# A change to a kernel

A Trainium2 kernel in raw Bass. Each change is traced through the code before it is run; then its result is given, and at the end why.

## The inputs

From the reference program:

~~~python
D_MODEL = 1024
BATCH = 1
SEQ = 1024
DEPTH = 1
DEC_BATCH = 8
DEC_SEQ = 8
PAST_LEN = 4096
PAGE_SIZE = 128
N_META = 16
N_HEADS = 8
QK_NOPE = 64
QK_ROPE = 32
QK_HEAD = QK_NOPE + QK_ROPE
V_HEAD = D_MODEL // N_HEADS
Q_LORA = 3 * D_MODEL // 8
KV_LORA = D_MODEL // 4
POOL_WIDTH = D_MODEL // 2
POOL_WINDOWS = (2, 4, 8, 16)
POOL_GROUPS = len(POOL_WINDOWS)
POOL_GROUP_WIDTH = POOL_WIDTH // POOL_GROUPS
POOL_GROUP_OUT = D_MODEL // POOL_GROUPS
POOL_STATE = max(POOL_WINDOWS) - 1
D_FF = 4 * D_MODEL
ROPE_BASE = 10000.0
EPS = 1e-6
Q_BLOCK = 128
SCALE = QK_HEAD ** -0.5
IN_WIDTHS = (POOL_WIDTH, Q_LORA, KV_LORA, QK_ROPE, 2 * D_MODEL)
D_IN = sum(IN_WIDTHS)
IN_SPLITS = tuple(int(s) for s in np.cumsum(IN_WIDTHS)[:-1])
kernel_name = "hybrid_pool_mla_decoder_step"
_drawn_inputs = setup_inputs
def setup_inputs(seed: int = 0) -> dict:
    key = jax.random.key(seed)
    ks = jax.random.split(key, 26)
    n_pages = PAST_LEN // PAGE_SIZE
    n_used = DEC_BATCH * n_pages
    n_phys = n_used + n_used // 4
    f32 = jnp.float32
    def nrm(k, shape, scale):
        return jax.random.normal(k, shape, f32) * scale
    def gain(k, n):
        return 1.0 + 0.1 * jax.random.normal(k, (n,), f32)
    page_table = jax.random.permutation(ks[5], n_phys)[:n_used].reshape(DEC_BATCH, n_pages).astype(jnp.int32)
    return {
        "x_prompt": nrm(ks[0], (BATCH, SEQ, D_MODEL), 1.0),
        "x_sample": nrm(ks[1], (DEC_BATCH, DEC_SEQ, D_MODEL), 1.0),
        "cache_kv_latent": nrm(ks[2], (n_phys, PAGE_SIZE, KV_LORA), 1.0),
        "cache_k_rope": nrm(ks[3], (n_phys, PAGE_SIZE, QK_ROPE), 1.0),
        "state_pool": nrm(ks[4], (DEC_BATCH, POOL_STATE, POOL_WIDTH), 1.0),
        "page_table": page_table,
        "meta_tokens": nrm(ks[6], (N_META, D_MODEL), 1.0),
        "g_attn": gain(ks[7], D_MODEL),
        "w_in": nrm(ks[8], (D_MODEL, D_IN), D_MODEL ** -0.5),
        "g_q_lat": gain(ks[9], Q_LORA),
        "w_uq": nrm(ks[10], (Q_LORA, N_HEADS * QK_HEAD), Q_LORA ** -0.5),
        "g_kv_lat": gain(ks[11], KV_LORA),
        "g_qn_nope": gain(ks[12], QK_NOPE),
        "g_qn_rope": gain(ks[13], QK_ROPE // 2),
        "w_uk": nrm(ks[14], (KV_LORA, N_HEADS, QK_NOPE), KV_LORA ** -0.5),
        "g_kn_nope": gain(ks[15], QK_NOPE),
        "g_kn_rope": gain(ks[16], QK_ROPE // 2),
        "w_uv": nrm(ks[17], (KV_LORA, N_HEADS, V_HEAD), KV_LORA ** -0.5),
        "w_pool_map": nrm(ks[18], (POOL_GROUPS, POOL_GROUP_WIDTH, POOL_GROUP_OUT), POOL_GROUP_WIDTH ** -0.5),
        "pool_scale": gain(ks[19], D_MODEL),
        "w_o": nrm(ks[20], (D_MODEL, D_MODEL), D_MODEL ** -0.5),
        "g_mlp": gain(ks[21], D_MODEL),
        "w_ff1": nrm(ks[22], (D_MODEL, D_FF), D_MODEL ** -0.5),
        "w_ff2": nrm(ks[23], (D_FF, D_MODEL), D_FF ** -0.5),
    }
def setup_inputs(seed=0):
    import zlib
    import numpy as np
    out = dict(_drawn_inputs(seed))
    spreads = {}
    factors = {'cache_kv_latent': 4.093,
     'cache_k_rope': 7.526,
     'g_q_lat': 8.0,
     'g_qn_nope': 8.0,
     'g_qn_rope': 8.0,
     'g_kn_nope': 8.0,
     'g_kn_rope': 8.0}
    for name, (base, spread) in spreads.items():
        noise = np.random.default_rng([zlib.crc32(name.encode()), seed]).standard_normal(out[name].shape)
        drawn = base * np.exp(spread * noise) if base else spread * noise
        out[name] = __import__('jax').numpy.asarray(drawn.astype(out[name].dtype))
    for name, factor in factors.items():
        out[name] = (out[name] * factor).astype(out[name].dtype)
    return out
~~~

## The kernel

This version passes the check below. Parts that the changes do not touch are left out, as marked.

~~~python
from contextlib import ExitStack
import numpy as np
import concourse.bass as bass
from concourse import mybir
from concourse.alu_op_type import AluOpType as ALU
ACT = mybir.ActivationFunctionType
F32 = mybir.dt.float32
F32R = mybir.dt.float32r
I32 = mybir.dt.int32
AX = mybir.AxisListType
RMAX = bass.bass_isa.ReduceOp.max
P = 128
D = 1024
KD = D // P
# ... lines 15 to 28 left out
VH = 128
# ... lines 30 to 33 left out
GP = 4
# ... lines 35 to 71 left out
def three_pass(nc, out, lh, ll, rh, rl, first, last):
    nc.tensor.matmul(out, lh, rh, start=first, stop=False)
    nc.tensor.matmul(out, lh, rl, start=False, stop=False)
    return nc.tensor.matmul(out, ll, rh, start=False, stop=last)
def f32(ap):
    return ap.bitcast(F32)
def gate_chunks():
    cols = [P * g for g in range(4)]
    for j in range(KD):
        cols += [POOL + LAT + P * j, POOL + LAT + D + P * j]
    return cols
# ... lines 83 to 119 left out
def load_values(nc, A, T, E, p):
    cols = A["w_uv"].rearrange("(k p) h d -> p k (h d)", p=P)[:, :, 2 * VH * p:2 * VH * (p + 1)]
    nc.sync.dma_start(T["w_raw"][:], cols).then_inc(E["w_in"], 16)
def front(nc, A, C, ps, tiles, xh, xl, cTh, cTl, Q, G, y, block, T, E):
# ... lines 124 to 128 left out
    cols = gate_chunks()
    NCH = len(cols)
    with ExitStack() as ctx:
# ... lines 132 to 139 left out
        xn = early("fr_xn", [P, D])
        hsq = early("fr_hsq", [P, 2 * H * QK])
        x = early("fr_x", [P, 2, D])
# ... lines 143 to 195 left out
        def _(sp):
# ... lines 197 to 211 left out
            for c in range(2):
                sp.wait_ge(s["xnd"], N - (N - 1 + c) % 2)
                sp.dma_start(raw[:, c], w_all[:, :, cols[c]:cols[c] + P]).then_inc(mw_in[c], 16)
# ... lines 215 to 220 left out
            for c in range(2, NCH):
                sp.wait_ge(M["wl"], c - 1)
                sp.dma_start(raw[:, c % 2], w_all[:, :, cols[c]:cols[c] + P]).then_inc(mw_in[c % 2], 16)
# ... lines 224 to 235 left out
        def _(pool):
            pool.dma_start(C["g_attn"][:], row(A["g_attn"]).broadcast_to([P, D])).then_inc(gain_in, 16)
# ... lines 238 to 280 left out
        def _(act):
            def copy_qk(i):
                r, par = tiles[i][1], i % 2
# ... lines 284 to 289 left out
                for half in range(2):
                    nc.scalar.activation(qk[0:r, par, 0, 4 * half:4 * half + 4, :],
                                         ps[0:r, 4 + half, 0:4 * QK].rearrange("p (h d) -> p h d", d=QK),
                                         ACT.Copy).then_inc(s["qkc"], 1)
                nc.scalar.activation(qk[0:r, par, 1, :, 0:NOPE], ps[0:r, 6, :].rearrange("p (h d) -> p h d", d=NOPE),
                                     ACT.Copy).then_inc(s["qkc"], 1)
            def square_x(i):
# ... lines 297 to 299 left out
                nc.scalar.activation(junk[0:r, 0:D], x[0:r, i % 2, :], ACT.Square,
# ... lines 301 to 303 left out
            def square_qk(i):
                r, par = tiles[i][1], i % 2
# ... lines 306 to 308 left out
                nc.scalar.activation(hsq[0:r, :], qk[0:r, par].rearrange("p a h d -> p (a h d)"),
# ... lines 310 to 312 left out
            def copy_lat(i):
                r, bank = tiles[i][1], lat_bank(i)
                act.wait_ge(s["latp"], i + 1)
                wait_past(act, s["ropek"], i)
                nc.scalar.activation(lat[0:r, 0:QL], ps[0:r, bank, 0:QL], ACT.Copy).then_inc(s["latc"], 1)
                nc.scalar.activation(lat[0:r, QL:LAT], ps[0:r, bank + 1, 0:LAT - QL], ACT.Copy).then_inc(s["latc"], 1)
# ... lines 319 to 452 left out
        def _(dve):
# ... lines 454 to 463 left out
            def window(u, t, lo, out, g, shape):
                src, w, n = u, 1, shape
                cut = (lambda ap, a, b: ap[:, a:b]) if len(u.shape) == 2 else (lambda ap, a, b: ap[:, :, a:b])
                for s in range(g + 1):
                    dst = t[s % 2]
                    link(nc.vector.tensor_tensor(cut(dst, 2 * w - 1, n), cut(src, 2 * w - 1, n), cut(src, w - 1, n - w),
                                                 ALU.add))
# ... lines 471 to 473 left out
            def mean_x(i):
                r = tiles[i][1]
                dve.wait_ge(s["ssx"], i + 1)
                nc.vector.tensor_scalar(st[0:r, i, 1:2], st[0:r, i, 0:1], 1.0 / D, EPS, ALU.mult, ALU.add).then_inc(s["vx"], 1)
            def rotate(i):
                r, tt, par = tiles[i][1], tiles[i][2], i % 2
                cos, sin = rope_of(tt, r)
                dve.wait_ge(s["qkc"], 3 * i + 2)
                q_rope = qk[0:r, par, 0, :, NOPE:QK]
# ... lines 483 to 489 left out
                nc.vector.tensor_tensor(q_rope, rt[0:r, 0], rt[0:r, 1], ALU.add).then_inc(s["roped"], 1)
                nc.vector.tensor_copy(qk[0:r, par, 1, :, NOPE:QK], b32(ckr[0:r, i % 2, KV:KV + ROPE], ROPE)).then_inc(s["roped"], 1)
# ... lines 492 to 501 left out
            def scale_qk(i):
                r, par = tiles[i][1], i % 2
                S = lambda a, b: st[0:r, i, a:b]
                dve.wait_ge(s["sq"], i + 1)
                nc.vector.tensor_reduce(S(16, 32), hsq[0:r, :].rearrange("p (h d) -> p h d", d=QK), AX.X,
                                        ALU.add).then_inc(s["ssh"], 1)
                dve.wait_ge(s["ssh"], i + 1)
                nc.vector.tensor_scalar(S(32, 48), S(16, 32), 1.0 / QK, EPS, ALU.mult, ALU.add).then_inc(s["vh"], 1)
# ... lines 510 to 512 left out
                allh = qk[0:r, par].rearrange("p a h d -> p (a h) d")
                nc.vector.tensor_tensor(allh, allh, S(64, 80).unsqueeze(2).broadcast_to([r, 2 * H, QK]),
                                        ALU.mult).then_inc(s["norm"], 1)
            def mean_lat(i):
                r = tiles[i][1]
                dve.wait_ge(s["ss2"], 2 * i + 2)
                nc.vector.tensor_scalar(st[0:r, i, 5:6], st[0:r, i, 3:4], 1.0 / QL, EPS, ALU.mult, ALU.add).then_inc(s["v2"], 1)
                nc.vector.tensor_scalar(st[0:r, i, 6:7], st[0:r, i, 4:5], 1.0 / KV, EPS, ALU.mult, ALU.add).then_inc(s["v2"], 1)
# ... lines 521 to 529 left out
            def scale_lat(i):
# ... lines 531 to 549 left out
                nc.vector.tensor_tensor(ckr[0:r, i % 2, KV:KV + ROPE], krt[0:r, 0, :], krt[0:r, 1, :],
                                        ALU.add).then_inc(s["ropek"], 1)
# ... lines 552 to 649 left out
        def _(pe):
            def turn_heads(i, half):
# ... lines 652 to 655 left out
                for a, bank, done, read in ((0, 0, "qtp", "qtc"), (1, 1, "ktp", "ktc")):
                    wait_past(pe, s[read], 2 * i + half)
                    for h in range(4 * half, 4 * half + 4):
                        last = nc.tensor.transpose(ps[0:QK, bank, (h % 4) * P:(h % 4) * P + r],
# ... lines 660 to 671 left out
            def latent(i, k, part):
                r, x0 = tiles[i][1], tiles[i][3]
                a, b = ((0, QL), (QL, LAT))[part]
                return three_pass(nc, ps[0:r, lat_bank(i) + part, 0:b - a], xh[:, k, x0:x0 + r], xl[:, k, x0:x0 + r],
# ... lines 676 to 687 left out
            def queries_and_keys(i):
# ... lines 689 to 701 left out
                for k in range(2):
                    last = three_pass(nc, ps[0:r, 6, :], cTh[:, k, c0:c0 + r], cTl[:, k, c0:c0 + r],
# ... lines 704 to 806 left out
def prompt_attention(nc, A, C, ps, cTh, cTl, Q, G, m, B, arrived, c_rows, block, T, E):
    NK = TP // P + 1
    QC = 512
    NT = QC // P
# ... lines 811 to 856 left out
    last_in = lambda bank, n: max(i for i in range(n) if bank_of[i] == bank)
    for n in range(N):
        free = [5, 6] if any(m - 2 <= n <= m + 1 for m in long_tiles.values()) else [4, 5, 6]
        bank_of.append(min(free, key=lambda bank: last_in(bank, n) if bank in bank_of else -1))
    with ExitStack() as ctx:
# ... lines 862 to 870 left out
        S = {k: sem("pa_" + k) for k in ("mask", "padded", "scores", "max", "exp", "rden", "scaled", "t", "hi", "lo", "pv", "out", "m")}
# ... lines 872 to 874 left out
        def row_of(t):
            tile, at = next(home for home in prob if t in home[1])
            a = sum(wide[at[0]:t])
# ... lines 878 to 993 left out
        def _(dve):
# ... lines 995 to 1003 left out
            def gate(j):
# ... lines 1005 to 1013 left out
                nc.vector.tensor_tensor(mixed[:, u % 2], mixed[:, u % 2], gm[:, u % 2, 0], ALU.add).then_inc(S["m"], 1)
            for n in range(N + 3):
                if n >= N:
                    gate(n - 3)
                    continue
# ... lines 1019 to 1043 left out
        def _(pe):
            def score(s):
                u, t = s // NT, tile_of(s)
                h, _qc = units[u]
                tile = slice(P * t, P * (t + 1))
# ... lines 1049 to 1057 left out
                for a, b, at in chunks_of(t):
                    from_ = max(a, seen[t] - P)
                    last = three_pass(nc, flat[:, at:at + b - a], qh[h % 2][:, tile], ql[h % 2][:, tile], kh[h % 2][:, a:b],
                                      kl[h % 2][:, a:b], True, from_ >= b)
                    if from_ < b:
                        c = from_ - (seen[t] - P)
                        last = nc.tensor.matmul(flat[:, at + from_ - a:at + b - a], late_r[:], ident_r[:, c:c + b - from_],
                                                start=False, stop=True)
                last.then_inc(S["scores"], 1)
            def product(j):
# ... lines 1068 to 1074 left out
                vcols = slice((h % 2) * VH, (h % 2 + 1) * VH)
                last = three_pass(nc, ps[:, 7, a:b], vh[0:r, (h // 2) % 2, kt, vcols], vl[0:r, (h // 2) % 2, kt, vcols],
# ... lines 1077 to 1080 left out
            for n in range(N + 3):
                if n < N:
# ... lines 1083 to 1087 left out
                    bank = bank_of[n]
                    if bank in bank_of[:n]:
                        pe.wait_ge(S["lo"], last_in(bank, n) + 1)
                    over = [s for s in long_tiles if long_tiles[s] <= n]
                    if bank == 4 and over:
                        pe.wait_ge(S["exp"], max(over) + 1)
                    if kind == "value":
                        if n == first_value[p]:
                            pe.wait_ge(S["w_lo"], p + 1)
                        r = slice(TS + P * i, TS + P * i + keys_of[i])
                        for rc in range(2):
                            last = three_pass(nc, ps[0:keys_of[i], bank, 0:2 * VH], cTh[:, rc, r], cTl[:, rc, r],
                                              w_h[p % 2][:, rc, :], w_l[p % 2][:, rc, :], rc == 0, rc == 1)
                    else:
# ... lines 1102 to 1106 left out
                        for t in range(max(NT * qc, i - 1), NT * qc + NT):
                            last = nc.tensor.transpose(ps[0:keys_of[i], bank, P * (t % NT):P * (t % NT) + P],
# ... lines 1109 to 1166 left out
    sp = nc.sync
# ... lines 1168 to 1180 left out
def sample_attention(nc, A, C, ps, B, arrived, block):
    HQ = H * NNEW
    HALF = H // 2 * NOPE
    NP = 4
    parts = [slice(2 * GP * i, 2 * GP * (i + 1)) for i in range(NP)]
    with ExitStack() as ctx:
# ... lines 1187 to 1197 left out
        S = {k: sem("sa_" + k) for k in (
            "transposed", "hi", "lo", "krt", "krhi", "krlo", "q", "kn", "sq", "ssq", "rope", "ropec", "summed", "krsq", "krss",
            "var", "sd", "rinv", "scaled", "most", "newcopied", "pair", "lmax", "turned", "top", "spread", "gmax",
            "shifted", "exp", "prob_hi", "prob_lo", "const", "c_hi", "c_lo", "ctx", "ctx_copied", "folded", "rden", "ctxn", "mask0", "mask1", "mask", "zeros", "ones", "uk_hi", "uk_lo",
            "ukt", "ukt_c", "qr_hi", "qr_lo", "qt", "qt_hi", "qt_lo", "new", "s_new", "first", "second", "apart", "lower", "scaled_first", "joined")}
# ... lines 1203 to 1224 left out
        def pe_step(pe, g, valid):
# ... lines 1226 to 1246 left out
            def page(j):
# ... lines 1248 to 1254 left out
                keys = slice(j * P, (j + 1) * P)
                a, b = ps[:, kn_bank(j), 0:HALF + HQ], ps[:, kn_bank(j) + 1, 0:HALF]
                for rc in range(2):
                    hi, lo = cTh[:, p1, rc, keys], cTl[:, p1, rc, keys]
                    wa, wb = B["wq"][:, x // GS % 2, rc], B["w_late"][:, rc]
                    three_pass(nc, a, hi, lo, wa[:, 0, :], wa[:, 1, :], rc == 0, rc == 1)
                    last = three_pass(nc, b, hi, lo, wb[:, 0, :], wb[:, 1, :], rc == 0, rc == 1)
# ... lines 1262 to 1300 left out
            if valid(0):
# ... lines 1302 to 1304 left out
                hi, lo = (qrz[:, (b * 2 + part) * GP * HQ:(b * 2 + part + 1) * GP * HQ] for part in range(2))
                three_pass(nc, ps[:, 2, P:P + GP * HQ], krTh[:, g % 2, :], krTl[:, g % 2, :], hi, lo, True, True
# ... lines 1307 to 1321 left out
        def first_half(pe, t0, t1):
            for t in range(t0, t1):
                if t in (0, parts[1].start):
# ... lines 1325 to 1329 left out
        def act_step(act, g, valid):
# ... lines 1331 to 1338 left out
            def exponential(i):
# ... lines 1340 to 1342 left out
                piece = prob[:, b % 2, slice(parts[i].start, parts[i].stop + (i == NP - 1)), :]
# ... lines 1344 to 1384 left out
        def shift(eng, op, e, b, pieces):
# ... lines 1386 to 1388 left out
            for i in pieces:
                span = slice(parts[i].start, parts[i].stop + (i == NP - 1))
# ... lines 1391 to 1393 left out
        def dve_step(dve, g, valid):
            p1 = (g - 1) % 2
            def probabilities(j):
                if last_of(g, 5):
                    b = (g - 5) // GS
                    dve.wait_ge(S["prob_hi"], b * NP + j + 1)
                    nc.vector.tensor_tensor(prob_hl[:, parts[j], 1, :], prob[:, b % 2, parts[j], :], f32(prob_hl[:, parts[j], 0, :]),
                                            ALU.subtract).then_inc(S["prob_lo"], 1)
            def scores_and_norms(j):
# ... lines 1403 to 1409 left out
                nc.vector.tensor_tensor(summed[:, p1, j * HQ:(j + 1) * HQ], ps[:, kn_bank(j), HALF:HALF + HQ],
                                        rope[:, p1, j * HQ:(j + 1) * HQ], ALU.add).then_inc(S["summed"], 1)
                nc.vector.tensor_reduce(ss[:, p1, j * H:(j + 1) * H], sq[:, j % 2, :].rearrange("p (h d) -> p h d", d=NOPE),
                                        AX.X, ALU.add).then_inc(S["ssq"], 1)
# ... lines 1414 to 1480 left out
            if valid(1):
                dve.wait_ge(S["krsq"], g)
                nc.vector.tensor_reduce(krss[:, p1, :], krsq[:, p1, :, :], AX.X, ALU.add).then_inc(S["krss"], 1)
                dve.wait_ge(S["krss"], g)
                dve.wait_ge(S["ssq"], 4 * g)
                nc.vector.tensor_tensor(var[:, p1, :].rearrange("p (t h) -> p t h", h=H),
                                        ss[:, p1, :].rearrange("p (t h) -> p t h", h=H),
                                        krss[:, p1, :].unsqueeze(2).broadcast_to([P, GP, H]), ALU.add).then_inc(S["var"], 1)
        def pool_step(pool, g, valid):
            if last_of(g, 5):
# ... lines 1491 to 1493 left out
                for i in range(NP):
                    pool.wait_ge(S["exp"], b * NP + i + 1)
                    nc.gpsimd.tensor_tensor(turn[:, i:i + 1], eps[0:1, :], eps[0:1, :], ALU.mult)
                    nc.gpsimd.tensor_copy(prob_hl[:, parts[i], 0, :], prob[:, b % 2, parts[i], :]).then_inc(S["prob_hi"], 1)
# ... lines 1498 to 1526 left out
        qt_view = lambda part, rc: B["qt"][:, :, rc, part, :].rearrange("p b (h q) -> p b h q", h=H)
        keys_of = lambda part: ((B["wq"][:, 0, :, part, 0:HALF], w_uk[:, :, 0:HALF]), (B["wq"][:, 1, :, part, 0:HALF], w_uk[:, :, 0:HALF]),
                                (B["w_late"][:, :, part, :], w_uk[:, :, HALF:2 * HALF]))
        qrz_of = lambda j, part: B["qrz"][ROPE * j:ROPE * (j + 1), :, part, j, :].rearrange("p b (h q) -> p b h q", h=H)
        qr_of = lambda j: qr[ROPE * j:ROPE * (j + 1)].rearrange("p h (b q) -> p b h q", b=NSEQ)
        @block.tensor
        def _(pe):
# ... lines 1534 to 1553 left out
            for t in range(NPAGE // 2, NPAGE):
                if t in (parts[NP // 2].start, parts[NP - 1].start):
# ... lines 1556 to 1577 left out
        def _(dve):
# ... lines 1579 to 1582 left out
            nc.vector.tensor_tensor(B["fold"][:], C["ident"][:, 0:HQ], C["ident"][:, HQ:P], ALU.add)
# ... lines 1584 to 1600 left out
            nc.vector.tensor_tensor(B["s_new"][0:TS].rearrange("p b (h q) -> p b h q", h=H), per_seq(ps[0:TS, 7, :]),
                                    mask[:].unsqueeze(2).broadcast_to([TS, NSEQ, H, NNEW]), ALU.add).then_inc(S["s_new"], 1)
# ... lines 1603 to 1620 left out
def tail(nc, A, C, ps, room, B, m_rows, G, x_tiles, results, block, SA):
    NF = FF // FB
    NGR = 3
    LAP = 2 * NGR
    NS = NF * NGR
    NT = 9
# ... lines 1627 to 1631 left out
    with ExitStack() as ctx:
# ... lines 1633 to 1643 left out
        h8 = sb("h8", [P, D])
# ... lines 1645 to 1649 left out
        raw2 = sb("f_raw2", [P, 2, D])
        xn0 = room[:, 0:D]
# ... lines 1652 to 1657 left out
        w2h = late_h[:, 0:2 * D].rearrange("p (a n) -> p a n", a=2)
        w2l = late_l[:, 0:2 * D].rearrange("p (a n) -> p a n", a=2)
        zh = late_h[:, 2 * D:2 * D + 4 * 384].rearrange("p (b a n) -> p b a n", b=2, a=2)
        zl = late_l[:, 2 * D:2 * D + 4 * 384].rearrange("p (b a n) -> p b a n", b=2, a=2)
        z = room[:, D:D + 2 * 384].rearrange("p (a n) -> p a n", a=2)
        junk = raw2[:, 0, :]
        xn = [xn0, raw2[:, 1, :]]
        h07 = m
        h = [h07[:, t, :] for t in range(8)] + [h8[:]]
        gain = C["g_attn"]
        ctxT = h8[:].rearrange("p (c b h q) -> p c b h q", c=2, b=NSEQ, h=H)
        gs = gain[:].rearrange("p (w h n) -> p w h n", w=2, h=H)
        uv_in, gates_in = sem("sv_uv"), sem("sv_gates")
        in_o = [sem(f"o_w{i}") for i in range(4)]
        m_in = [sem(f"o_m{t}") for t in range(KD)]
        x_in = [sem(f"o_x{t}") for t in range(NT)]
        g_in = sem("o_gain")
        in1, in2, stored = sem("f_in1"), sem("f_in2"), sem("f_stored")
        folded = sem("f_folded")
        S = {k: sem("f_" + k) for k in ("ctx_turned", "ctx_copied", "values", "gated", "m8", "mh8", "ml8", "mh", "ml", "woh", "wol", "p", "h", "h8z", "ss", "var", "sd", "r", "xn", "tp", "hi",
                                        "lo", "w1h", "w1l", "w2h", "w2l", "p1", "relu", "z", "zh", "side", "zl", "p2", "y")}
        w_o = A["w_o"].rearrange("(k p) n -> p k n", p=P)
        w1 = A["w_ff1"].rearrange("(k p) f -> p k f", p=P)
        w2 = A["w_ff2"].rearrange("(c p) n -> p c n", p=P)
        @block.sync
        def _(sp):
            def load_m(k):
                sp.dma_start(m[:, k, :], m_rows[k]).then_inc(m_in[k], 16)
            def load_o(i):
                half, k = i // KD, i % KD
                if i >= 4:
                    sp.wait_ge(S["wol"], i - 3)
                sp.dma_start(o_raw[:, i % 4, :], w_o[:, k, 512 * half:512 * half + 512]).then_inc(in_o[i % 4], 16)
            sp.wait_ge(SA["ctx"], NG - 12)
            sp.dma_start(raw2[:], A["w_uv"].rearrange("(k p) h d -> p k (h d)", p=P)).then_inc(uv_in, 16)
            sp.wait_ge(SA["rope"], NG)
            for i in range(3):
                load_o(i)
            sp.wait_ge(SA["ctx"], NG - GS)
            for k in range(4):
                load_m(k)
            sp.wait_ge(SA["newcopied"], NSEQ)
            sp.wait_ge(SA["lmax"], NSEQ + 1)
            load_o(3)
            sp.wait_ge(SA["scaled"], NG)
            for w in range(2):
                sp.dma_start(gs[:, w], G[:, :, w, SEQ:TOK].rearrange("j p n -> p j n")).then_inc(gates_in, 16)
            for k in (4, 5):
                load_m(k)
            load_o(4)
            sp.wait_ge(SA["second"], 1)
            load_m(6)
            load_o(5)
            load_m(7)
            load_o(6)
            load_o(7)
            for i in range(KD, 2 * KD):
                load_o(i)
                if i == KD:
                    sp.wait_ge(S["m8"], 1)
                    sp.dma_start(gain[:], row(A["g_mlp"]).broadcast_to([P, D])).then_inc(g_in, 16)
            sp.wait_ge(S["wol"], 2 * KD)
            sp.dma_start(raw1[:], w1[:, :, 0:FB]).then_inc(in1, 16)
            sp.wait_ge(S["ss"], NT)
            sp.wait_ge(S["tp"], 2 * (NT - 1))
            sp.dma_start(raw2[:], w2[:, 0:2, :]).then_inc(in2, 16)
            with sp.Fori(1, NF) as fb:
                sp.wait_ge(S["w1l"], fb)
                sp.dma_start(raw1[:], w1[:, :, bass.ds(fb * FB, FB)]).then_inc(in1, 16)
                sp.wait_ge(S["w2l"], fb)
                sp.dma_start(raw2[:], w2[:, bass.ds(fb * 2, 2), :]).then_inc(in2, 16)
            y_p, y_s = results
            for n in range(NGR - 1):
                sp.wait_ge(S["y"], 6 * (NS - NGR) + 6 * (n + 1))
                sp.dma_start(y_p[:, 3 * n:3 * n + 3, :], h07[:, 3 * n:3 * n + 3, :]).then_inc(stored, 16)
            last = 6 * (NS - 1)
            sp.wait_ge(folded, 2)
            sp.dma_start(y_s, h8[0:TS, :]).then_inc(stored, 16)
            sp.wait_ge(S["y"], last + 4)
            sp.dma_start(y_p[:, 6, :], h07[:, 6, :]).then_inc(stored, 16)
# ... lines 1738 to 1745 stand in the diff
                pool.wait_ge(S["ml"], t + 1)
                pool.dma_start(h[t], x_tiles[t]).then_inc(x_in[t], 16)
            pool.wait_ge(S["values"], 1)
            nc.gpsimd.memset(h8[TS:P, :], 0.0).then_inc(S["h8z"], 1)
            pool.dma_start(h8[0:TS, :], x_tiles[8]).then_inc(x_in[8], 16)
        def steps(emit, eng):
            for t in range(LAP):
                emit(eng, t, t, 0, lambda x, t=t: 0 <= t - x, True)
            with eng.Fori(1, NS // LAP) as lap:
                for k in range(LAP):
                    emit(eng, k, lap * LAP + k, lap, lambda x: True, True)
            for t in range(NS, NS + 3):
                emit(eng, t % LAP, t, t // LAP, lambda x, t=t: t - x < NS, False)
        def side_count(lap, k, a):
            return 4 * lap + (2 * ((k - 2) // NGR) + a + 1)
        def square(t):
            r = tiles[t][1]
            nc.scalar.wait_ge(S["h"], NT + t + 1)
            nc.scalar.activation(junk[0:r, :], h[t][0:r, :], ACT.Square, accum_out=st[0:r, t, 0:1]).then_inc(S["ss"], 1)
            nc.scalar.wait_ge(S["var"], t + 1)
            nc.scalar.activation(st[0:r, t, 2:3], st[0:r, t, 1:2], ACT.Sqrt).then_inc(S["sd"], 1)
        def turned(t, half):
            bank = 6 if t == NT - 1 else 2 * (t % 2)
            return ps[:, bank + half, :].rearrange("p (a b) -> p a b", b=P)[:, :, 0:tiles[t][1]]
        def columns(x, t, half):
            return x[:, 4 * half:4 * half + 4, P * t:P * t + tiles[t][1]]
        def high(t):
            for half in range(2):
                nc.scalar.wait_ge(S["tp"], 2 * t + half + 1)
                nc.scalar.activation(columns(mh, t, half), turned(t, half), ACT.Copy).then_inc(S["hi"], 1)
        def low(t):
            for half in range(2):
                nc.vector.wait_ge(S["hi"], 2 * t + half + 1)
                nc.vector.tensor_tensor(columns(ml, t, half), turned(t, half), f32(columns(mh, t, half)),
                                        ALU.subtract).then_inc(S["lo"], 1)
        def transpose_tile(pe, t):
            r = tiles[t][1]
            pe.wait_ge(S["xn"], t + 1)
            if 2 <= t < NT - 1:
                pe.wait_ge(S["lo"], 2 * (t - 1))
            for k in range(KD):
                last = nc.tensor.transpose(turned(t, k // 4)[:, k % 4, :], xn[t % 2][0:r, k * P:(k + 1) * P],
                                           C["ident"][0:r, 0:r])
                if k % 4 == 3:
                    last.then_inc(S["tp"], 1)
        def pe_step(pe, k, t, lap, valid, more):
            if valid(2):
                n, par, wp = (k - 2) % NGR, k % 2, ((k - 2) % LAP) // NGR
                fb = lap * 2 + (k - 2) // NGR
                pe.wait_ge(S["w1l"], fb + 1)
                if not valid(5):
                    pe.wait_ge(S["lo"], (14, 16, 18)[n])
                c0, w = groups[n][0], width[n]
                for a in range(2):
                    if valid(4):
                        pe.wait_ge(S["relu"], 2 * t + (a - 7))
                    for kk in range(KD):
                        last = three_pass(nc, ps[:, 2 * par + a, 0:w], w1h[:, wp, kk, a * P:(a + 1) * P],
                                          w1l[:, wp, kk, a * P:(a + 1) * P], mh[:, kk, c0:c0 + w], ml[:, kk, c0:c0 + w],
                                          kk == 0, kk == KD - 1)
                    last.then_inc(S["p1"], 1)
                    if not valid(3) and a == 0:
                        transpose_tile(pe, NT - 1)
            if valid(3):
                n, par, wp = (k - 3) % NGR, (k + 1) % 2, ((k - 3) % LAP) // NGR
                fb = lap * 2 + (k - 3) // NGR
                pe.wait_ge(S["w2l"], fb + 1)
                pe.wait_ge(S["zl"], 2 * t - 4)
                for i, (tile, half) in enumerate(pieces[n]):
                    bank = 4 + (6 * ((k - 3) % LAP) + i) % 4
                    if valid(4) or i >= 4:
                        pe.wait_ge(S["y"], 6 * t + (i - 21))
                    elif i == 0:
                        pe.wait_ge(S["h"], 2 * NT)
                    elif i == 2:
# ... lines 1821 to 1829 stand in the diff
                        for a in range(2):
                            nc.tensor.matmul(ps[0:TS, bank, :], both[a][:, 0:TS], w2l[:, a, out], start=False, stop=False)
                        last = nc.tensor.matmul(ps[:, bank, :], both[1], w2h[:, 1, out], start=False, stop=True)
                    last.then_inc(S["p2"], 1)
        def w1_high(act, k, fb):
            act.wait_ge(in1, 16 * (fb + 1))
            nc.scalar.activation(w1h[:, k // NGR], raw1[:], ACT.Copy).then_inc(S["w1h"], 1)
        def act_step(act, k, t, lap, valid, more):
            if k % NGR == 0 and valid(3):
                fb = lap * 2 + (k // NGR - 1)
                act.wait_ge(in2, 16 * (fb + 1))
                if valid(6):
                    act.wait_ge(S["p2"], 18 * fb)
                nc.scalar.activation(w2h, raw2[:], ACT.Copy).then_inc(S["w2h"], 1)
            if more and k % NGR == 1 and valid(2):
                fb = lap * 2 + k // NGR
                if valid(6):
                    act.wait_ge(S["p1"], 6 * fb - 6)
                w1_high(act, k, fb)
            if valid(2):
                n, par = (k - 2) % NGR, k % 2
                w = width[n]
                for a in range(2):
                    act.wait_ge(S["p1"], 2 * t + (a - 3))
                    if valid(3):
                        act.wait_ge(S["zl"], 2 * t + (a - 5))
                    nc.scalar.activation(z[:, a, 0:w], ps[:, 2 * par + a, 0:w], ACT.Relu).then_inc(S["relu"], 1)
                    if not valid(3) and a == 0:
                        high(NT - 1)
                for a in range(2):
                    act.wait_ge(S["z"], 2 * t + (a - 3))
                    if valid(4):
                        act.wait_ge(S["p2"], 6 * t - 18)
                    nc.scalar.activation(zh[:, par, a, 0:w], z[:, a, 0:w], ACT.Copy).then_inc(S["zh"], 1)
        def w1_low(dve, k, fb):
            dve.wait_ge(S["w1h"], fb + 1)
            nc.vector.tensor_tensor(w1l[:, k // NGR], raw1[:], f32(w1h[:, k // NGR]), ALU.subtract).then_inc(S["w1l"], 1)
        def dve_step(dve, k, t, lap, valid, more):
            if k % NGR == 0 and valid(3):
                dve.wait_ge(S["w2h"], lap * 2 + k // NGR)
                nc.vector.tensor_tensor(w2l, raw2[:], f32(w2h), ALU.subtract).then_inc(S["w2l"], 1)
            if more and k % NGR == 1 and valid(2):
                w1_low(dve, k, lap * 2 + k // NGR)
            if valid(2):
                n, par = (k - 2) % NGR, k % 2
                w = width[n]
                for a in range(2):
                    dve.wait_ge(S["relu"], 2 * t + (a - 3))
                    nc.vector.tensor_tensor(z[:, a, 0:w], z[:, a, 0:w], z[:, a, 0:w], ALU.mult).then_inc(S["z"], 1)
                    if not valid(3) and a == 0:
                        low(NT - 1)
                for a in range(2):
                    dve.wait_ge(S["zh"], 2 * t + (a - 3))
                    if n == NGR - 1:
                        nc.vector.tensor_tensor(zh[:, par, a, w:w + TS], z[:, a, w - TS:w], f32(zh[:, par, a, w - TS:w]),
                                                ALU.subtract).then_inc(S["side"], 1)
                        w = w - TS
                        dve.wait_ge(S["side"], side_count(lap, k, a))
                    nc.vector.tensor_tensor(zl[:, par, a, 0:w], z[:, a, 0:w], f32(zh[:, par, a, 0:w]),
                                            ALU.subtract).then_inc(S["zl"], 1)
                    w = width[n]
            if valid(3):
                n = (k - 3) % NGR
                for i, (tile, half) in enumerate(pieces[n]):
# ... lines 1894 to 1899 stand in the diff
                        nc.vector.tensor_tensor(part[0:TS], part[0:TS], part[TS:2 * TS], ALU.add).then_inc(folded, 1)
        @block.tensor
        def _(pe):
            def product(half, k, n):
                t, r = tiles[n % NT]
                bank = 4 + n % 4 if half else n % 8
                return three_pass(nc, ps[0:r, bank, :], mh[:, k, P * t:P * t + r], ml[:, k, P * t:P * t + r],
                                  woh[half][:, k, :], wol[half][k], k == 0, k == KD - 1)
            def head(k, ns):
                pe.wait_ge(S["wol"], k + 1)
                pe.wait_ge(S["ml"], k + 1)
                for n in ns:
                    last = product(0, k, n)
                    if k == KD - 1:
                        last.then_inc(S["p"], 1)
            pe.wait_ge(SA["gmax"], NSEQ + 1)
            pe.wait_ge(SA["summed"], GP * NG)
            pe.wait_ge(SA["sq"], GP * NG)
            pe.wait_ge(SA["scaled_first"], 1)
            head(0, (0, 1, 2, 4))
            pe.wait_ge(SA["ctxn"], NSEQ)
            for rc in range(2):
                for b in range(NSEQ):
                    last = nc.tensor.transpose(ps[:, 5 + rc, b * TS:(b + 1) * TS], ctxs[:, b, rc * P:(rc + 1) * P],
                                               C["ident"][0:TS, 0:TS])
                last.then_inc(S["ctx_turned"], 1)
            head(0, (3,))
            head(1, range(5))
            pe.wait_ge(uv_in, 16)
            pe.wait_ge(S["ctx_copied"], 2)
            for j in range(H):
                for rc in range(2):
                    last = nc.tensor.matmul(ps[:, 7, j * TS:(j + 1) * TS], raw2[:, rc, j * VH:(j + 1) * VH],
                                            ctxT[:, rc, :, j, :], start=rc == 0, stop=rc == 1)
            last.then_inc(S["values"], 1)
            for k in range(2):
                head(k, (5, 6))
            pe.wait_ge(S["gated"], 1)
            for k in range(2):
                head(k, (7,))
            for k in range(2, KD):
                head(k, range(NT - 1))
            for n in range(NT - 1, 2 * NT):
                half, i = n // NT, n % NT
                if half:
                    pe.wait_ge(S["h"], n - 3)
                else:
                    pe.wait_ge(S["h"], 1)
                    pe.wait_ge(S["ml8"], 1)
                for k in range(KD):
                    if i == 0:
                        pe.wait_ge(S["wol"], KD * half + k + 1)
                    last = product(half, k, n)
                last.then_inc(S["p"], 1)
                if half and i >= 1:
                    transpose_tile(pe, i - 1)
            steps(pe_step, pe)
        @block.scalar
        def _(act):
            act.wait_ge(SA["kn"], GP * NG)
            for i in range(2 * KD):
                half, k = i // KD, i % KD
                if i == 3:
                    for rc in range(2):
                        act.wait_ge(S["ctx_turned"], rc + 1)
                        nc.scalar.activation(ctxT[:, rc].rearrange("p b h q -> p (b h q)"), ps[:, 5 + rc, :], ACT.Copy
                                             ).then_inc(S["ctx_copied"], 1)
                    act.wait_ge(SA["first"], 1)
                act.wait_ge(in_o[i % 4], 16 * (i // 4 + 1))
                if i == KD:
                    act.wait_ge(S["m8"], 1)
                    nc.scalar.activation(mh[:, :, SEQ:TOK], m8[:], ACT.Copy).then_inc(S["mh8"], 1)
                nc.scalar.activation(woh[half][:, k, :], o_raw[:, i % 4, :], ACT.Copy).then_inc(S["woh"], 1)
                if not half:
                    act.wait_ge(m_in[k], 16)
                    nc.scalar.activation(mh[:, k, 0:SEQ], m[:, k, :], ACT.Copy).then_inc(S["mh"], 1)
            for t in range(NT):
                square(t)
                if t >= 1:
                    high(t - 1)
                if t == 3:
# ... lines 1981 to 1986 stand in the diff
                half, (t, r) = n // NT, tiles[n % NT]
                bank = 4 + n % 4 if half else n % 8
                dve.wait_ge(S["p"], n + 1)
                part = h[t][0:r, 512 * half:512 * half + 512]
                nc.vector.tensor_tensor(part, part, ps[0:r, bank, :], ALU.add).then_inc(S["h"], 1)
            end = NSEQ - 1
            dve.wait_ge(SA["first"], 1)
            dve.wait_ge(SA["lower"], 1)
            nc.vector.tensor_scalar(B["acc"][:], ps[0:HQ, 2, 0:KV + 1], B["lower"][:, 0:1], None, ALU.mult).then_inc(SA["scaled_first"], 1)
            for k in range(KD):
                if k == 2:
                    dve.wait_ge(SA["second"], 1)
                    dve.wait_ge(SA["scaled_first"], 1)
                    nc.vector.tensor_tensor(B["acc"][:], B["acc"][:], ps[0:HQ, 3, 0:KV + 1], ALU.add).then_inc(SA["joined"], 1)
                    dve.wait_ge(SA["joined"], 1)
                    nc.vector.reciprocal(B["rden"][:, end:end + 1], B["acc"][:, KV:KV + 1]).then_inc(SA["rden"], 1)
                    dve.wait_ge(SA["rden"], NSEQ)
                    nc.vector.tensor_scalar(ctxs[:, end, :], B["acc"][:, 0:KV], B["rden"][:, end:end + 1], None, ALU.mult).then_inc(SA["ctxn"], 1)
                if k == 4:
                    dve.wait_ge(S["values"], 1)
                    dve.wait_ge(gates_in, 32)
                    nc.vector.tensor_tensor(m8[:], ps[:, 7, :].rearrange("p (h n) -> p h n", h=H), gs[:, 1], ALU.mult
                                            ).then_inc(S["gated"], 1)
                    dve.wait_ge(S["gated"], 1)
                    nc.vector.tensor_tensor(m8[:], m8[:], gs[:, 0], ALU.add).then_inc(S["m8"], 1)
                dve.wait_ge(S["woh"], k + 1)
                nc.vector.tensor_tensor(wol[0][k], o_raw[:, k % 4, :], f32(woh[0][:, k, :]), ALU.subtract).then_inc(S["wol"], 1)
                dve.wait_ge(S["mh"], k + 1)
                nc.vector.tensor_tensor(ml[:, k, 0:SEQ], m[:, k, :], f32(mh[:, k, 0:SEQ]), ALU.subtract).then_inc(S["ml"], 1)
            dve.wait_ge(S["mh8"], 1)
            nc.vector.tensor_tensor(ml[:, :, SEQ:TOK], m8[:], f32(mh[:, :, SEQ:TOK]), ALU.subtract).then_inc(S["ml8"], 1)
            for k in range(KD):
                i = KD + k
                dve.wait_ge(S["woh"], i + 1)
                nc.vector.tensor_tensor(wol[1][k], o_raw[:, i % 4, :], f32(woh[1][:, k, :]), ALU.subtract).then_inc(S["wol"], 1)
            for n in range(NT):
                dve.wait_ge(x_in[n], 16)
                add(n)
            dve.wait_ge(g_in, 16)
            dve.wait_ge(S["h8z"], 1)
            for t in range(NT):
                r = tiles[t][1]
                add(NT + t)
                dve.wait_ge(S["ss"], t + 1)
                nc.vector.tensor_scalar(st[0:r, t, 1:2], st[0:r, t, 0:1], 1.0 / D, EPS, ALU.mult, ALU.add).then_inc(S["var"], 1)
                dve.wait_ge(S["sd"], t + 1)
                nc.vector.reciprocal(st[0:r, t, 3:4], st[0:r, t, 2:3]).then_inc(S["r"], 1)
                dve.wait_ge(S["r"], t + 1)
                if t >= 2:
                    dve.wait_ge(S["tp"], 2 * (t - 1))
                nc.vector.scalar_tensor_tensor(out=xn[t % 2][0:r, :], in0=h[t][0:r, :], scalar=st[0:r, t, 3:4],
                                               in1=gain[0:r, :], op0=ALU.mult, op1=ALU.mult).then_inc(S["xn"], 1)
                if t >= 1:
                    low(t - 1)
                if t == 3:
                    w1_low(dve, 1, 0)
            steps(dve_step, dve)
def program(nc, A, y):
    with ExitStack() as whole:
        sb, _sem = allocator(nc, whole)
        ps = whole.enter_context(nc.psum_tensor("ps", [P, 8, 512], F32))
        C = {
            "ident": sb("ident", [P, P]), "rope": sb("rope", [P, INNER_ROPE_TILES * 64]),
            "g_attn": sb("g_attn_b", [P, D]), "g_ql": sb("g_ql_b", [P, QL]), "g_kv": sb("g_kv_b", [P, KV]),
            "gqk": sb("gqk", [QK, 1]), "pages": sb("pages", [1, NSEQ * NPAGE], I32),
        }
        Q = [nc.dram_tensor(name, (QK, H, TS + TP), F32).ap() for name in ("q_rows", "k_rows")]
        c_rows, kr_rows = nc.dram_tensor("c_rows", (TS, KV), F32).ap(), nc.dram_tensor("kr_rows", (TS, ROPE), F32).ap()
        G = nc.dram_tensor("gated", (KD, P, 2, TOK), F32).ap()
        m = nc.dram_tensor("mixed", (KD, P, SEQ), F32).ap()
        xs = A["x_sample"].rearrange("b q n -> (b q) n")
        xp = A["x_prompt"].rearrange("b (t p) n -> (b t) p n", p=P)
        tiles = [([(0, TS, xs), (TS, TS + META, A["meta_tokens"])], TS + META, 0, SEQ, 0,
                  [(0, TS, y["c_s"], y["kr_s"]), (TS, TS + META, y["c_p"][0, 0:META, :], y["kr_p"][0, 0:META, :]),
                   (0, TS, c_rows, kr_rows)])]
        for t in range(8):
            a = META + P * t
            tiles.append(([(0, P, xp[t])], P, 1 + t, P * t, TS + a, [(0, P, y["c_p"][0, a:a + P, :], y["kr_p"][0, a:a + P, :])]))
        B = sample_tiles(nc, C)
        arrived = {k: nc.alloc_semaphore("sa_in_" + k) for k in ("uk", "qk", "qr", "rows", "zeros")}
# ... lines 2067 to 2081 left out
        with ExitStack() as rest:
# ... lines 2083 to 2086 left out
            y_p = y["y_p"].rearrange("b (t p) n -> p (b t) n", p=P)
            tail(nc, A, C, ps, room, B, m, G, [xp[t] for t in range(8)] + [xs],
                 (y_p, y["y_s"].rearrange("b q n -> (b q) n")), block, SA)
# ... lines 2090 to 2092 left out
_OUTS = [("y_p", (1, SEQ, D)), ("y_s", (NSEQ, NNEW, D)), ("c_p", (1, TP, KV)), ("kr_p", (1, TP, ROPE)),
         ("state_p", (1, STATE, POOL)), ("c_s", (TS, KV)), ("kr_s", (TS, ROPE)), ("state_s", (NSEQ, STATE, POOL))]
def kernel(**inputs):
# ... lines 2096 to 2099 left out
    for name in _INS:
        a = np.ascontiguousarray(inputs[name])
        arrays["in_" + name] = a
        A[name] = nc.dram_tensor("in_" + name, a.shape, mybir.dt.from_np(a.dtype), kind="ExternalInput").ap()
    table = rope_table()
    arrays["rope_table"] = table
    A["rope_table"] = nc.dram_tensor("rope_table", table.shape, F32, kind="ExternalInput").ap()
# ... lines 2107 to 2110 left out
    got = {name: r.results[0]["out_" + name] for name, _ in _OUTS}
    got["c_s"] = got["c_s"].reshape(NSEQ, NNEW, KV)
    got["kr_s"] = got["kr_s"].reshape(NSEQ, NNEW, ROPE)
    return tuple(got[n] for n in ("y_p", "y_s", "c_p", "kr_p", "state_p", "c_s", "kr_s", "state_s"))
~~~

## The check

Each version is built for the chip and then run in the instruction-level simulator with its race detector on. The run must end, and the outputs must be finite and agree with the reference within bounds. A version can fail by a data race, a semaphore race, a deadlock, NaN or inf, wrong values, a read of memory that it has not written, or a refusal by the build. The simulator fills memory that was never written with NaN and refuses most reads of bytes that still belong to an earlier tile.

## Change 1, to the kernel above

~~~diff
--- before.py
+++ after.py
@@ -1738,8 +1738,8 @@
             sp.wait_ge(S["y"], last + 5)
             sp.dma_start(y_p[:, 7, 0:512], h07[:, 7, 0:512]).then_inc(stored, 16)
             sp.wait_ge(S["y"], last + 6)
-            sp.dma_start(y_p[:, 7, 512:D], h07[:, 7, 512:D]).then_inc(stored, 16)
-            sp.wait_ge(stored, 16 * (NGR - 1 + 4))
+            sp.dma_start(y_p[:, 7, 512:768], h07[:, 7, 512:768]).then_inc(stored, 16)
+            sp.wait_ge(stored, 16 * (NGR - 1 + 5))
         @block.gpsimd
         def _(pool):
             for t in range(8):
@@ -1821,9 +1821,18 @@
                         pe.wait_ge(S["lo"], 2 * NT)
                     tc, out = (tile % NGR) * P, slice(512 * half, 512 * half + 512)
                     if tile < 8:
-                        for a in range(2):
-                            last = three_pass(nc, ps[:, bank, :], zh[:, par, a, tc:tc + P], zl[:, par, a, tc:tc + P],
-                                              w2h[:, a, out], w2l[:, a, out], a == 0, a == 1)
+                        parts = 1 if valid(2) or i < 5 else 2
+                        for q in range(parts):
+                            n_q = 512 // parts
+                            cols = slice(512 * half + n_q * q, 512 * half + n_q * (q + 1))
+                            if q:
+                                bank = 4 + (6 * ((k - 3) % LAP) + i + 1) % 4
+                                pe.wait_ge(S["y"], 6 * t + (i - 20))
+                            for a in range(2):
+                                last = three_pass(nc, ps[:, bank, 0:n_q], zh[:, par, a, tc:tc + P], zl[:, par, a, tc:tc + P],
+                                                  w2h[:, a, cols], w2l[:, a, cols], a == 0, a == 1)
+                            if q + 1 < parts:
+                                last.then_inc(S["p2"], 1)
                     else:
                         both = [zh[:, par, a, tc:tc + 2 * TS] for a in range(2)]
                         nc.tensor.matmul(ps[:, bank, :], both[0], w2h[:, 0, out], start=True, stop=False)
@@ -1894,6 +1903,12 @@
                     bank = 4 + (6 * ((k - 3) % LAP) + i) % 4
                     part = h[tile][:, 512 * half:512 * half + 512]
                     dve.wait_ge(S["p2"], 6 * t + (i - 17))
+                    if i == 5 and not valid(2):
+                        nc.vector.tensor_tensor(part[:, 0:256], part[:, 0:256], ps[:, bank, 0:256], ALU.add).then_inc(S["y"], 1)
+                        dve.wait_ge(S["p2"], 6 * t + (i - 16))
+                        nc.vector.tensor_tensor(part[:, 256:512], part[:, 256:512], ps[:, 4 + (bank - 3) % 4, 0:256], ALU.add
+                                                ).then_inc(S["y"], 1)
+                        continue
                     nc.vector.tensor_tensor(part, part, ps[:, bank, :], ALU.add).then_inc(S["y"], 1)
                     if tile == NT - 1 and not valid(2):
                         dve.wait_ge(S["y"], 6 * (NS - 1) + i + 1)
@@ -1981,6 +1996,8 @@
                     w1_high(act, 1, 0)
             act.wait_ge(S["p"], 2 * NT)
             steps(act_step, act)
+            act.wait_ge(S["y"], 6 * NS + 1)
+            act.dma_start(results[0][:, 7, 768:D], h07[:, 7, 768:D]).then_inc(stored, 16)
         @block.vector
         def _(dve):
             def add(n):
~~~

### Trace

1. The diff, hunk by hunk.
- Hunk 1, sync queue: the last store of `y_p[:, 7, 512:D]` shrinks to `512:768`; the final wait on `stored` rises from `16 * (NGR - 1 + 4)` to `16 * (NGR - 1 + 5)`.
- Hunk 2, `pe_step`: when `valid(2)` is false and `i == 5`, the second-layer product is split into two 256-column parts; part 1 goes to the next bank, with a new wait on `S["y"]` and one more `S["p2"]` increment.
- Hunk 3, `dve_step`: for the same piece, two 256-column adds into `h[tile]`, a second wait on `S["p2"]`, two `S["y"]` increments, then `continue`.
- Hunk 4, ScalarE: after `steps`, a wait for `S["y"] >= 6 * NS + 1` and a DMA of `h07[:, 7, 768:D]` to `results[0]`, incrementing `stored`.

2. Which step takes the new path. The epilogue runs `t = NS, NS+1, NS+2` with `valid(x) = t - x < NS`. `valid(2)` is false only at `t = NS+2`, where `valid(3)` holds. In the prologue, `valid(3)` implies `valid(2)`; in the `Fori` both are true. So only the last step splits. `w2[:, ds(fb * 2, 2), :]` gives FB = 256, NF = 16, NS = 48, t = 50, k = 50 % 6 = 2, n = (-1) % 3 = 2, `(k - 3) % LAP = 5`.

3. Which tile is piece 5? The definition of `pieces` is left out. The sync queue fixes it: `last = 282`, tile 6 is stored at `last + 4`, tile 7 `0:512` at `last + 5`, tile 7 `512:D` at `last + 6`, and `folded` reaches 2 from tile 8. So pieces 0 and 1 are tile 8, 2 and 3 are tile 6, 4 and 5 are tile 7; `i = 5` is tile 7, half 1. The `tile < 8` branch is taken, and the `continue` skips no fold, since `tile == NT - 1` is false.

4. Banks at t = 50: `4 + (30 + i) % 4` gives 6, 7, 4, 5, 6, 7 for i = 0..5. Part q = 0 writes `ps[:, 7, 0:256]`. Part q = 1 takes `4 + (30 + 5 + 1) % 4 = 4`. VectorE reads `4 + (7 - 3) % 4 = 4`. The two engines agree on bank 4. Reassigning `bank` on TensorE harms nothing later, as `i = 5` ends the loop.

5. Is bank 4 still being read when q = 1 writes it? Its last user is piece i = 2 of this step. Steps t = 3..49 give 6 increments each, 282 in all; piece i raises `y` to 283 + i, so i = 2 gives 285. The new wait is `6 * 50 + (5 - 20) = 285`, exactly that add. Each `y` increment rides on the add itself and all come from VectorE in order. The printed wait for i = 5, `300 + (5 - 21) = 284`, frees bank 7 after piece 1. Both banks are free when written.

6. Does VectorE read bank 7 while TensorE writes the same bank? The Trainium skill, "PSUM — Partial Sum Buffer", states that two engines on one bank and quadrant collide even at different columns. `p2` stands at 282 before the step and at 287 after i = 4. The q = 0 increment makes 288, the trailing `last.then_inc(S["p2"], 1)` on the q = 1 matmul makes 289. VectorE waits `300 + (5 - 17) = 288` and reads bank 7; TensorE is then on bank 4. It waits `300 + (5 - 16) = 289` and reads bank 4, after the last matmul of the kernel's loop. No bank is shared in time.

7. Accumulation flags. Each part runs `three_pass` with `a == 0` as first, so its first matmul has `start=True` in a bank of its own, and five more accumulate on columns 0:256. The same skill page states that this flag clears the bits of the whole bank, which holds no other open group. Columns: q = 0 is 512:768, q = 1 is 768:1024 of `w2h[:, a]`, `w2l[:, a]`; `part[:, 0:256]` and `part[:, 256:512]` are those columns of `h[7]`. For every other piece `parts = 1`, `n_q = 512` and `cols` equals `out`. The sums are unchanged.

8. Other waits on `p2` and `y`. ScalarE waits `18 * fb` and `6 * t - 18`; its last uses are t = 48 (fb = 8 * 2 - 1 = 15, value 270) and t = 49 (276), below the new counts. `dve.wait_ge(S["y"], 6 * (NS - 1) + i + 1)` asks 283 and 284 for tile 8. The extra increments come with the last piece on each semaphore, so no value up to 287 shifts its meaning.

9. Neighbours on VectorE. The two new adds write disjoint columns of `h[7]`, each with one SBUF input and one PSUM input in fp32. Columns 512:1024 of `h[7]` were last written by piece 5 of step t = 47, raising `y` to 270. TensorE waited for `y >= 284` before the matmuls that raise `p2` to 288, so that write is complete before the new read.

10. Sync store of `512:768`: it waits `last + 6 = 288`, now the first of the two adds (i = 4 gave 287). That add writes exactly `h07[:, 7, 512:768]`, as `h[7] = h07[:, 7, :]`. The second add, running beside the DMA, touches 768:1024 only. The ranges do not meet.

11. ScalarE store: it waits `6 * 48 + 1 = 289`, the second add, and reads `h07[:, 7, 768:1024]`. `results[0]` is `y_p`, the view the sync queue unpacks. The Trainium skill, "DMA: Bandwidth & Descriptors", lists a plain DMA from the ACT queue as hardware-generated like one from SP; source SBUF, destination DRAM, both fp32, rows of 1024 contiguous bytes. The stores to tile 7 cover 0:512, 512:768 and 768:1024 once each.

12. The count on `stored`. Sync issues 2 group stores, `y_s`, tile 6, tile 7 first half, tile 7 `512:768`: 6 DMAs, 96. ScalarE adds one: 112. The wait is `16 * (2 + 5) = 112`. Can a mix of increments from two queues meet it early? That page warns that a partial count on a shared semaphore can be filled by a later DMA. Here the only wait is for the full total, which needs all seven transfers complete. The warning does not apply to this wait.

13. Deadlock. TensorE's new wait (285) depends on VectorE's i = 2 add, which needs `p2 >= 285`, raised by piece 2 earlier in TensorE's order. ScalarE's wait at 289 is reached by the second add; nothing VectorE or TensorE needs from ScalarE stands behind it. Sync's 112 needs only those. No cycle forms. No buffer or semaphore is added.

14. Weighing. Banks, columns and the counts 285, 288, 289 and 112 all agree across the four engines. The riskiest new access is the q = 1 matmul into bank 4, closed by `pe.wait_ge(S["y"], 6 * t + (i - 20))`; next is the two-queue use of `stored`, closed by the wait for the full 112. The order of `pieces` is inferred from the store waits rather than printed. The version is expected to pass.

Verdict before the run: it passes the check (chance of passing: 90 in 100).

### Result

The version passed the check. It also gave the right result on a Trainium2 chip.

## Why change 1 passed

A near version failed with a data race:

~~~text
PsumBankConflict: PSUM bank conflict (core 0): DVE READ(ps) and the earlier PE WRITE(ps) both use PSUM bank 7, partitions 0-31, and nothing orders them: the earlier instruction is PE instruction #12492 and engine DVE is only synchronized with PE instructions through #12486.
Prior Instruction I-24094 :  PE Matmult out=[dt.float32@ps_set+3840:[[4096, 128], [1, 256]]] in=[dt.float32r@f_late_h_set+1792:[[4096, 128], [1, 256]], dt.float32r@f_late_l_set+3328:[[3584, 128], [1, 128]]] start_tensor_calc=False stop_tensor_calc=True tile_size=(128, 128) tile_position=(0, 0)  update:S[f_p2]++1
[cut]
~~~

From that version to this one:

~~~diff
--- before.py
+++ after.py
@@ -1824,8 +1824,11 @@
                         parts = 1 if valid(2) or i < 5 else 2
                         for q in range(parts):
-                            at = slice(512 // parts * q, 512 // parts * (q + 1))
-                            cols = slice(512 * half + at.start, 512 * half + at.stop)
+                            n_q = 512 // parts
+                            cols = slice(512 * half + n_q * q, 512 * half + n_q * (q + 1))
+                            if q:
+                                bank = 4 + (6 * ((k - 3) % LAP) + i + 1) % 4
+                                pe.wait_ge(S["y"], 6 * t + (i - 20))
                             for a in range(2):
-                                last = three_pass(nc, ps[:, bank, at], zh[:, par, a, tc:tc + P], zl[:, par, a, tc:tc + P],
+                                last = three_pass(nc, ps[:, bank, 0:n_q], zh[:, par, a, tc:tc + P], zl[:, par, a, tc:tc + P],
                                                   w2h[:, a, cols], w2l[:, a, cols], a == 0, a == 1)
                             if q + 1 < parts:
@@ -1904,5 +1907,5 @@
                         nc.vector.tensor_tensor(part[:, 0:256], part[:, 0:256], ps[:, bank, 0:256], ALU.add).then_inc(S["y"], 1)
                         dve.wait_ge(S["p2"], 6 * t + (i - 16))
-                        nc.vector.tensor_tensor(part[:, 256:512], part[:, 256:512], ps[:, bank, 256:512], ALU.add
+                        nc.vector.tensor_tensor(part[:, 256:512], part[:, 256:512], ps[:, 4 + (bank - 3) % 4, 0:256], ALU.add
                                                 ).then_inc(S["y"], 1)
                         continue
~~~

The fragile place is the split of the last piece (`i == 5`, `not valid(2)`). TensorE raises `S["p2"]` to 288 after the first 256 columns and goes on with six more matmuls while VectorE reads those columns.

The Trainium skill, "PSUM — Partial Sum Buffer", gives the rule: two engines on one bank and quadrant collide even at disjoint columns.

The near version wrote `ps[:, bank, at]`, both parts in bank 7. The message names the prior matmul I-24094: offset 3840 = 7 × 512 + 256, 256 columns, `update:S[f_p2]++1`, the last one of part `q = 1`. VectorE was synchronized only through #12486, six instructions before #12492. The reading instruction is cut; the synchronization point identifies it as the add of `ps[:, bank, 0:256]`, which waits for 288 only, since the second add waits for 289, raised by I-24094 itself.

This version sets `bank = 4 + (6 * ((k - 3) % LAP) + i + 1) % 4`, which is 4, and VectorE reads `4 + (bank - 3) % 4`, also 4, after 289. Bank 4 was last read by piece 2, so `pe.wait_ge(S["y"], 6 * t + (i - 20))`, value 285, holds the write until that add completes; the older wait reached only 284. A version without that wait: not run. The chip run also gave the right result.

The trace in hindsight. Steps 4 to 6 decided it: part `q = 1` in bank 4, the wait at 285, and the reads at 288 and 289; the near version's message confirms the same-bank risk of step 6, while the wait at 285 was not tested apart. Recounts hold: 282, 285, 288, 289, 270, 276 and 112. Step 3 rested on left-out lines, inferring `pieces` from the store waits; step 2 inferred FB = 256 and NS = 48. The near version's message supports step 4: bank 7, with 256 columns and six matmuls per part. On the doubt of step 14 over the order of `pieces`, the message's input offsets place piece 5 at tile 7, half 1: 1792 = 1024 + 768 in `late_h`, and 3328 = 2048 + 768 + 384 + 128 in `late_l`. The order of the other pieces stays inferred; the passing runs agree with it and with the two-queue total on `stored`.

To carry over. When a matmul output is split so that VectorE can read the first part early, check that the part still being written lies in another PSUM bank, since disjoint columns do not help. Then check that TensorE waits for the last reader of the borrowed bank.
